# A change to a kernel

A Trainium2 kernel in Tile. Each change is traced through the code before it is run; then its result is given, and at the end why.

## The inputs

From the reference program:

~~~python
D_MODEL = 1024
BATCH = 1
SEQ = 2048
DEPTH = 1
D_MIX = 2 * D_MODEL
HEAD_DIM = 64
A_WIDTH = D_MIX // 4
A_HEADS = A_WIDTH // HEAD_DIM
B_WIDTH = D_MIX // 4
B_HEADS = B_WIDTH // HEAD_DIM
C_WIDTH = D_MIX // 2
C_HEADS = C_WIDTH // HEAD_DIM
CONV_A_WIDTH = 31
GMLP_CHUNK = 128
SSM_STATE = 128
SSM_GROUPS = 2
SSM_CONV = 4
SSD_CHUNK = 128
D_CONV_C = C_WIDTH + 2 * SSM_GROUPS * SSM_STATE
D_IN_PROJ = 2 * A_WIDTH + 2 * B_WIDTH + C_WIDTH + D_CONV_C + C_HEADS
D_FF = 4 * D_MODEL
EPS = 1e-5
kernel_name = "hybrid_conv_gmlp_ssd_trunk"
_first_inputs = setup_inputs
_narrow_inputs = setup_inputs
~~~

The reference program's inputs, by name, type and shape:

~~~text
x: float32 [1, 2048, 1024]
norm1_g: float32 [1, 1024]
w_in: float32 [1, 1024, 4624]
conv_a_w: float32 [1, 31, 512]
conv_a_b: float32 [1, 512]
ln_a_g: float32 [1, 512]
ln_a_b: float32 [1, 512]
ln_b_g: float32 [1, 512]
ln_b_b: float32 [1, 512]
w_spatial: float32 [1, 8, 128, 128]
b_spatial: float32 [1, 8, 128]
conv_c_w: float32 [1, 4, 1536]
conv_c_b: float32 [1, 1536]
dt_bias: float32 [1, 16]
a_log: float32 [1, 16]
d_skip: float32 [1, 16]
norm_c_g: float32 [1, 1024]
w_out: float32 [1, 2048, 1024]
norm2_g: float32 [1, 1024]
w_ff1: float32 [1, 1024, 4096]
w_ff2: float32 [1, 4096, 1024]
final_g: float32 [1024]
~~~

## The kernel

This version passes the check below. Parts that the changes do not touch are left out, as marked.

~~~python
from contextlib import ExitStack
import concourse.bass as bass
import concourse.tile as tile
from concourse import mybir
from concourse.masks import make_identity
from concourse._compat import with_exitstack
F32 = mybir.dt.float32
F32R = mybir.dt.float32r
AF = mybir.ActivationFunctionType
ALU = mybir.AluOpType
PSUM = bass.MemoryType.PSUM
DRAM = bass.MemoryType.DRAM
P = 128
S = 2048
D = 1024
T = 1024
NHALF = S // T
NB = T // 512
KT = D // P
NCH = T // P
EPS = 1e-5
A_OFF, U_OFF, V_OFF, Z_OFF, X_OFF, DT_OFF = 0, 1024, 1536, 2048, 3072, 4608
TAPS_A = 31
TAPS_C = 4
FB = 2
ORDER = ("a0 x8 x10 d0 x0 x1 a1 x2 x3 z0 z1 z2 z3 s0 a2 x9 x11 x4 x5 z4 a3 x6 x7 b0 b1 z5 b2 b3 z6 z7 s1",) * NHALF
RAWB = 4
EVAC, PRI_S, PRI_L, PRI_X = 600, 60, 150, 300
LAG_S, LAG_A1, LAG_A2, LAG_B1, LAG_B2, LAG_N, LAG_DT, LAG_H = 3000, 12000, 5000, 1000, 5000, 5000, 20000, 4000
LAG_I, LAG_E, LAG_X = 16000, 6000, -6000
# ... lines 31 to 37 left out
):
    nc = tc.nc
    x2 = x[0]
    out2 = out[0]
    win, wout, wff1, wff2 = w_in[0], w_out[0], w_ff1[0], w_ff2[0]
    def pool(stack, name, bufs=1, **kw):
        return stack.enter_context(tc.tile_pool(name=name, bufs=bufs, **kw))
    dram = pool(ctx, "dram", space=DRAM)
    y_d = [dram.tile([2 * D, T], F32, name=f"y_d{h}") for h in range(NHALF)]
    xbc_d = [dram.tile([1536, T], F32, name=f"xbc_d{h}") for h in range(NHALF)]
    zs_d = [dram.tile([D, T], F32, name=f"zs_d{h}") for h in range(NHALF)]
    acs_d = [dram.tile([P, P], F32, name=f"acs_d{h}") for h in range(NHALF)]
    x1_d = [dram.tile([T, D], F32, name=f"x1_d{h}") for h in range(NHALF)]
    h2_d = [dram.tile([D, T], F32, name=f"h2_d{h}") for h in range(NHALF)]
    const = pool(ctx, "const")
    opnd = pool(ctx, "opnd", bufs=KT * NB)
    mixers = ctx.enter_context(ExitStack())
    constm = pool(mixers, "constm")
    ssd = pool(mixers, "ssd", bufs=2, reuse_waits="tile")
    ph2 = ctx.enter_context(ExitStack())
    wp = pool(ph2, "wp", bufs=2, side="right", reuse_waits="tile")
    ph1 = ctx.enter_context(ExitStack())
    cv = pool(ph1, "cv", bufs=2, side="right", reuse_waits="tile")
    psb_stack = ctx.enter_context(ExitStack())
    psb = pool(psb_stack, "psb", bufs=2, space=PSUM)
    psa_stack = ctx.enter_context(ExitStack())
    psa = pool(psa_stack, "psa", bufs=2, space=PSUM, side="right")
    def hi_lo(name):
        return (opnd.tile([P, 512], F32R, tag="hi", name=f"hi_{name}"),
                opnd.tile([P, 512], F32R, tag="lo", name=f"lo_{name}"))
    ident = const.tile([P, P], F32, name="ident")
    make_identity(nc, ident)
    mhalf = const.tile([P, 16], F32, name="mhalf")
    nc.vector.memset(mhalf, -0.5)
    vecs = const.tile([P, 56], F32, name="vecs")
    N1, N2, NG, CAB, LAG, LAB, LBG, LBB, CCB = 0, 8, 16, 24, 28, 32, 36, 40, 44
    tri = constm.tile([P, P], F32, name="tri")
# ... lines 75 to 77 left out
    ones = constm.tile([P, P], F32, name="ones")
    nc.vector.memset(ones, 1.0)
    cen = constm.tile([P, P], F32, name="cen")
# ... lines 81 to 84 left out
    avg512 = constm.tile([P, 2], F32, name="avg512")
    nc.vector.memset(avg512, 1.0 / 512)
    caw = constm.tile([P, TAPS_A * 4], F32, name="caw")
    ccw = constm.tile([P, TAPS_C * 12], F32, name="ccw")
    dsk = constm.tile([P, 8], F32, name="dsk")
    dtb = constm.tile([P, 16], F32, name="dtb")
    sel = constm.tile([P, 16], F32, name="sel")
# ... lines 92 to 94 left out
    negA = constm.tile([P, 16], F32, name="negA")
    bsp = constm.tile([P, 4, P], F32, name="bsp")
    wsT = constm.tile([P, 8, P], F32, name="wsT")
    def setup_load(rows):
        st = cv.tile([P, P], F32, tag="sm", name="st", bufs=3)
        for r0, ap, m in rows:
            nc.scalar.dma_start(st[r0:r0 + m, :], ap)
        return st
    def setup_tr(st, n, dst):
        tp = psb.tile([P, 512], F32, tag="tr", name="tp")
        nc.tensor.transpose(out=tp[:, :n], in_=st[:n, :], identity=ident[:n, :n])
        nc.vector.tensor_copy(dst, tp[:, :n])
    def setup_first():
        setup_tr(setup_load([(0, norm1_g[0].rearrange("(r p) -> r p", p=P), 8)]), 8, vecs[:, 0:8])
    def setup_rest():
# ... lines 110 to 118 left out
        dbc = cv.tile([P, 16], F32, tag="v8", name="dbc")
# ... lines 120 to 126 left out
        wsp = cv.tile([P, 8, P], F32, tag="aa", name="wsp", bufs=1)
# ... lines 128 to 136 left out
    def setup_spatial(wsp):
        yield clk.pe + 1500
        for q in range(2):
            tp = psb.tile([P, 512], F32, tag="tr", name="tpw")
# ... lines 141 to 144 left out
        for q in range(2):
            tp = psb.tile([P, 512], F32, tag="tr", name="tpr")
# ... lines 147 to 155 left out
    clk = Clk()
    gens = []
    def V(n, after=0.0):
        clk.dve = max(clk.dve, clk.pe, after) + n / 0.96 + 70
        return clk.dve
    def A(n, after=0.0):
        clk.act = max(clk.act, clk.pe, after) + n / 1.2 + 150
        return clk.act
    def G(n, after=0.0):
        clk.pool = max(clk.pool, clk.pe, after) + n * 2.4 + 200
        return clk.pool
    def pump():
        for _ in range(8):
            moved = False
            for g in list(gens):
                if g[0] <= clk.pe:
                    moved = True
                    try:
                        g[0] = next(g[1])
                    except StopIteration:
                        gens.remove(g)
            if not moved:
                break
    def finish(keys):
        while any(g[2] in keys for g in gens):
            clk.pe = max(clk.pe, min(g[0] for g in gens if g[2] in keys))
            pump()
    def spawn(gen, key):
        gens.append([clk.pe, gen, key])
    def evac():
        return tc.high_priority(offset=EVAC)
    def split_w(pl, src, nk, ncol, tag, name, rk, bufs=2, rbufs=2, rpl=None):
        hi = pl.tile([P, nk, ncol], F32R, tag=tag + "hi", name=f"whi_{name}", bufs=bufs)
        lo = pl.tile([P, nk, ncol], F32R, tag=tag + "lo", name=f"wlo_{name}", bufs=bufs)
        sv = src.rearrange("(k p) c -> p k c", p=P)
        with evac():
            for k0 in range(0, nk, rk):
                raw = (rpl or pl).tile([P, rk, ncol], F32, tag=tag + "raw", name=f"wraw_{name}_{k0}", bufs=rbufs)
                nc.sync.dma_start(raw, sv[:, k0:k0 + rk, :])
                nc.scalar.copy(hi[:, k0:k0 + rk, :], raw)
                nc.vector.tensor_sub(lo[:, k0:k0 + rk, :], raw, hi[:, k0:k0 + rk, :].bitcast(F32))
                A(rk * ncol)
                V(rk * ncol)
        return hi, lo
    def mm3(pairs, n):
        for i, outs in enumerate(pairs):
            for j, (ps, (lh, ll), (rh, rl)) in enumerate(outs):
                nc.tensor.matmul(ps, lh, rh, start=(i == 0 and j == 0), stop=False)
                nc.tensor.matmul(ps, lh, rl, start=False, stop=False)
                nc.tensor.matmul(ps, ll, rh, start=False, stop=(i == n - 1 and j == len(outs) - 1))
                clk.pe += 3 * (109.0 if rh.shape[-1] <= 256 else 216.0)
            if i % 4 == 3:
                pump()
    def load_split(src, name, g=None):
        hi, lo = hi_lo(name)
        raw = const.tile([P, 512], F32, tag="raw", name=f"raw_{name}", bufs=RAWB)
        with evac():
            nc.sync.dma_start(raw, src)
            if g is None:
                nc.scalar.copy(hi, raw)
                nc.vector.tensor_sub(lo, raw, hi.bitcast(F32))
            else:
                nc.scalar.activation(hi, raw, AF.Copy, scale=g)
                nc.vector.scalar_tensor_tensor(lo, raw, g, hi.bitcast(F32), op0=ALU.mult, op1=ALU.subtract)
        A(512)
        V(512)
        return hi, lo
    def rstd_of(ss, n, scale, eps_first=True):
        nc.gpsimd.tensor_scalar(ss, ss, scale, EPS, op0=ALU.mult, op1=ALU.add)
        nc.gpsimd.tensor_tensor(ss, ss, mhalf[:, 0:n], op=ALU.pow)
        clk.pool += n * 170
        return G(n)
    prev = {}
    dts = {}
    ystat = constm.tile([P, NHALF * NCH * 2], F32, name="ystat")
    def ssd_load(h, c, g):
# ... lines 232 to 234 left out
        xch = ssd.tile([P, 6, P], F32, tag="xch", name=f"xch_{u}")
# ... lines 236 to 238 left out
        zs = ssd.tile([P, 4, P], F32, tag="zs", name=f"zs_{u}")
        nc.sync.dma_start(zs, zs_d[h].rearrange("(j p) t -> p j t", p=P)[:, 4 * g:4 * g + 4, tok])
        abc = ssd.tile([P, 8, P], F32, tag="abc", name=f"abc_{u}")
# ... lines 242 to 244 left out
    def ssd_s1(w, old):
# ... lines 246 to 249 left out
        tr = psb.tile([P, 512], F32, tag="tr", name=f"tr_{u}")
        nc.tensor.matmul(tr[:, 0:P], bT, cT, start=True, stop=True)
        nc.tensor.transpose(out=tr[:, P:2 * P], in_=bT, identity=ident)
        tx = psb.tile([P, 512], F32, tag="tr", name=f"tx_{u}")
# ... lines 254 to 258 left out
        cbm = ssd.tile([P, P], F32, tag="cbm", name=f"cbm_{u}")
        nc.vector.tensor_mul(cbm, tr[:, 0:P], tri)
        V(P)
        btok = ssd.tile([P, P], F32, tag="btok", name=f"btok_{u}")
        nc.scalar.copy(btok, tr[:, P:2 * P])
        A(P)
        xdt = ssd.tile([P, 512], F32, tag="xdt", name=f"xdt_{u}")
# ... lines 266 to 269 left out
        dec = ssd.tile([P, 16], F32, tag="dec", name=f"dec_{u}")
# ... lines 271 to 275 left out
        xdec = ssd.tile([P, 512], F32, tag="xdec", name=f"xdec_{u}", bufs=1)
# ... lines 277 to 279 left out
        e_t = ssd.tile([P, 8, P], F32, tag="e", name=f"e_{u}")
# ... lines 281 to 284 left out
        nc.scalar.activation(e_t, e_t, AF.Exp, scale=-1.0)
# ... lines 286 to 288 left out
        if not w["first"]:
            cx = ssd.tile([P, 4, P], F32, tag="cx", name=f"cx_{u}")
# ... lines 291 to 297 left out
    def ssd_s2(w):
        u, g, first, xdt, e_t, cx, xch = w["u"], w["g"], w["first"], w["xdt"], w["e"], w["cx"], w["xch"]
        if not first:
            op = psb.tile([P, 512], F32, tag="st", name=f"op_{u}", bufs=1)
# ... lines 302 to 308 left out
        yp = psb.tile([P, 512], F32, tag="y", name=f"yp_{u}", bufs=1)
# ... lines 310 to 315 left out
        y2 = ssd.tile([P, 4, P], F32, tag="y2", name=f"y2_{u}")
# ... lines 317 to 327 left out
        sq = ssd.tile([P, 4, P], F32, tag="sq", name=f"sq_{u}", bufs=1)
# ... lines 329 to 334 left out
    def ssd_state(w):
        u, g, first = w["u"], w["g"], w["first"]
        if not w["last"]:
            sp = psb.tile([P, 512], F32, tag="st", name=f"sp_{u}", bufs=1)
            nc.tensor.matmul(sp, w["btok"], w["xdec"], start=True, stop=True)
            clk.pe += 858
            if first:
                prev[g] = ssd.tile([P, 512], F32, tag=f"prev{g}", name=f"prev{g}", bufs=1)
# ... lines 343 to 350 left out
    def ssd_s3(w, tr):
        vp = tr[:, 2 * P:2 * P + 2]
        nc.tensor.matmul(vp, w["sq"][:, 0, :], avg512, start=True, stop=True)
        clk.pe += 212
        col = (w["h"] * 2 + w["g"]) * NCH + w["c"]
        nc.scalar.copy(ystat[:, col:col + 1], vp[:, 0:1])
        A(1)
    def ssd_half(h, g):
        units = [(c, g) for c in range(NCH)]
        n = len(units)
        ws = [ssd_load(h, *units[0])]
        yield clk.pe + (LAG_I if g else 6000)
        for i in range(n + 2):
# ... lines 364 to 370 left out
            with tc.high_priority(offset=PRI_S):
                if i < n:
                    ssd_s1(ws[i], old)
                elif old is not None:
                    ssd_s3(old, psb.tile([P, 512], F32, tag="tr", name=f"vp_{old['u']}"))
# ... lines 376 to 378 left out
    halo_a = constm.tile([P, 4, TAPS_A - 1], F32, name="halo_a")
    halo_c = constm.tile([P, 12, TAPS_C - 1], F32, name="halo_c")
    nc.vector.memset(halo_a, 0.0)
    nc.vector.memset(halo_c, 0.0)
    def norm1_load(h, nb, where):
        xs = []
        ss = constm.tile([P, 4], F32, tag="ss", name=f"ss_{h}_{nb}", bufs=2)
        for i, (pl, tag, n, bufs) in enumerate(where):
            r0 = h * T + nb * 512 + i * P
            parts = []
            junk = cv.tile([P, D], mybir.dt.bfloat16, tag="junk", name=f"junk_{h}_{nb}_{i}", bufs=1)
            for c0 in range(0, D, n):
                xt = pl.tile([P, n], F32, tag=tag, name=f"xt_{h}_{nb}_{i}_{c0}", bufs=bufs)
# ... lines 392 to 394 left out
                else:
                    s2 = constm.tile([P, 1], F32, tag="ssb", name=f"ssb_{h}_{nb}_{i}")
# ... lines 397 to 406 left out
    def norm1_tr(hT, xs, nb):
        hT[nb] = []
        for k in range(KT):
# ... lines 410 to 412 left out
            tp = pl.tile([P, 512], F32, tag=tag, name="tpx")
# ... lines 414 to 423 left out
    def proj(hT, w, n):
        if n == 1:
            finish([("h", 1)])
            mid()
        ps = psa.tile([P, 512], F32, tag="mm", name="mm")
        def pairs():
            for k in range(KT):
                while len(hT[n]) < min(KT, k + 3):
                    next(lead)
                yield [(ps, (w[0][:, k, :], w[1][:, k, :]), hT[n][k])]
        mm3(pairs(), KT)
        return ps
    def centred(src, name):
        with tc.high_priority(offset=PRI_L):
            return centred_(src, name)
    def centred_(src, name):
        pc = psa.tile([P, 512], F32, tag="ln", name=f"pc_{name}")
# ... lines 441 to 443 left out
        sq = cv.tile([P, 512], F32, tag="sq", name=f"sq_{name}")
        nc.scalar.activation(sq, pc, AF.Square)
        t = A(512)
        v8 = cv.tile([P, 8], F32, tag="v8", name=f"v8_{name}")
# ... lines 448 to 455 left out
    def gen_a(h, t, ht):
        while a_done[0] < 4 * h + t:
            yield clk.pe + 1000
        acc = cv.tile([P, T], F32, tag="aa", name=f"ca_{h}_{t}", bufs=1)
# ... lines 460 to 469 left out
        for n in range(NB):
# ... lines 471 to 474 left out
            tp = psa.tile([P, 512], F32, tag="ln", name=f"ta_{h}_{t}_{n}")
# ... lines 476 to 478 left out
            yt = cv.tile([P, 512], F32, tag="yt", name=f"ya_{h}_{t}_{n}")
# ... lines 480 to 483 left out
    def seg_a(h, hT, t):
# ... lines 485 to 487 left out
        ht = cv.tile([P, TAPS_A - 1 + T], F32, tag="ha", name=f"ht_{h}_{t}", bufs=2)
# ... lines 489 to 491 left out
        def gate(n):
            pg = proj(hT, wg, n)
            sgs[n] = cv.tile([P, 512], F32, tag="ev", name=f"sg_{h}_{t}_{n}", bufs=3)
            with evac():
                nc.scalar.activation(sgs[n], pg, AF.Sigmoid)
            A(512)
        def value(n):
            pv = proj(hT, wv, n)
            o = TAPS_A - 1 + n * 512
            with evac():
                nc.vector.tensor_mul(ht[:, o:o + 512], pv, sgs[n])
            V(512)
# ... lines 504 to 519 left out
    def gen_b(h, t, n, gv, ug):
# ... lines 521 to 523 left out
        pm = psa.tile([P, 512], F32, tag="ln", name="pm")
# ... lines 525 to 530 left out
        yt = cv.tile([P, 512], F32, tag="yt", name=f"yb_{h}_{t}_{n}")
# ... lines 532 to 538 left out
    def seg_b(h, hT, t):
# ... lines 540 to 542 left out
        for n in range(NB):
            pv = proj(hT, w, n)
            gv = cv.tile([P, 512], F32, tag="gv", name=f"gv_{h}_{t}_{n}", bufs=2)
# ... lines 546 to 550 left out
        for n in range(NB):
            pu = proj(hT, w, n)
            ug = cv.tile([P, 512], F32, tag="ev", name=f"ug_{h}_{t}_{n}", bufs=3)
# ... lines 554 to 556 left out
            spawn(gen_b(h, t, n, gvs[n], ug), ("b", h))
    def gen_x(h, j, cin, acc):
        for k in range(TAPS_C - 1):
            with tc.high_priority(offset=PRI_X):
                nc.vector.scalar_tensor_tensor(acc, cin[:, k:k + T], ccw[:, k * 12 + j:k * 12 + j + 1], acc,
                                               op0=ALU.mult, op1=ALU.add)
            V(T)
            yield clk.dve + LAG_X
        nc.scalar.activation(acc, acc, AF.Silu)
        A(T)
        nc.gpsimd.dma_start(xbc_d[h][j * P:(j + 1) * P, :], acc)
    def seg_x(h, hT, j):
        w = getw()
        for n in range(NB):
            ps = proj(hT, w, n)
            if n == 0:
                cin = cv.tile([P, TAPS_C - 1 + T], F32, tag="big", name=f"cin_{h}_{j}", bufs=4)
                acc = cv.tile([P, T], F32, tag="big", name=f"cc_{h}_{j}", bufs=4)
# ... lines 575 to 585 left out
    def gen_dt(h, drs):
        yield clk.act + 1500
        td = psa.tile([P, 512], F32, tag="ln", name="td")
# ... lines 589 to 592 left out
        sp = constm.tile([P, P], F32, tag="sp", name=f"sp{h}", bufs=2)
        nc.vector.tensor_add(sp.rearrange("p (c h) -> p c h", h=16), td[:, 0:P].rearrange("p (c h) -> p c h", h=16),
                             dtb.unsqueeze(1).to_broadcast([P, 8, 16]))
        e = cv.tile([P, P], F32, tag="sm", name="e", bufs=3)
        nc.scalar.activation(e, sp, AF.Abs)
        nc.scalar.activation(e, e, AF.Exp, scale=-1.0)
        l = cv.tile([P, P], F32, tag="sm", name="l", bufs=3)
        q = cv.tile([P, P], F32, tag="sm", name="q", bufs=3)
# ... lines 601 to 603 left out
        dz = cv.tile([P, P], F32, tag="sm2", name="dz", bufs=1)
# ... lines 605 to 611 left out
        da = cv.tile([P, P], F32, tag="sm", name="da", bufs=3)
# ... lines 613 to 616 left out
        pa = psa.tile([P, 512], F32, tag="ln", name="pa")
        nc.tensor.matmul(pa[:, 0:P], tri, da, start=True, stop=True)
        acs = constm.tile([P, P], F32, tag="acs", name=f"acs{h}", bufs=2)
# ... lines 620 to 622 left out
        pt = psa.tile([P, 512], F32, tag="ln", name="pt")
        nc.tensor.transpose(out=pt[:, 0:P], in_=acs, identity=ident)
        aT = cv.tile([P, P], F32, tag="sm", name="aT", bufs=3)
# ... lines 626 to 628 left out
    def seg_dt(h, hT):
        w = getw()
        drs = []
        for n in range(NB):
            if n == 1:
                finish([("h", 1)])
            ps = psa.tile([P, 512], F32, tag="mm", name="mm")
# ... lines 636 to 642 left out
            dr = cv.tile([P, 512], F32, tag="ev", name=f"dr_{h}_{n}", bufs=3)
# ... lines 644 to 648 left out
    def seg_z(h, hT, j):
        w = getw()
        for n in range(NB):
            ps = proj(hT, w, n)
            if (h, j) == (NHALF - 1, 7):
                zt = ssd.tile([P, 512], F32, tag="e", name=f"zt_{h}_{j}_{n}")
            else:
                zt = cv.tile([P, 512], F32, tag="ev", name=f"zt_{h}_{j}_{n}", bufs=3)
            with evac():
                nc.scalar.activation(zt, ps, AF.Silu)
            A(512)
            nc.gpsimd.dma_start(zs_d[h][j * P:(j + 1) * P, n * 512:n * 512 + 512], zt)
    ctx.enter_context(tc.manual_schedule(engines={mybir.EngineType.PE}))
    def wtile(h, off, t, nm):
        return split_w(wp, win[:, off + t * P:off + (t + 1) * P], KT, P, "w", f"{nm}{h}{t}", 4, 2, 3)
    steps = []
# ... lines 665 to 674 left out
    def prefetch():
        if wq:
            h, off, t, nm = wq.pop(0)
            if nm == "d":
                wd = wp.tile([P, KT, 32], F32, tag="whi", name=f"wdt{h}", bufs=2)
                nc.vector.memset(wd, 0.0)
                nc.sync.dma_start(wd[:, :, 0:16], win[:, off:off + 16].rearrange("(k p) c -> p k c", p=P))
                wpre.append(wd)
            else:
                wpre.append(wtile(h, off, t, nm))
    def getw():
        prefetch()
        return wpre.pop(0)
    mids = []
    def mid():
        while mids:
            mids.pop(0)()
    hTs = [[None, None] for _ in range(NHALF)]
    BIG = [(cv, "big", D, 4)] * 4
# ... lines 694 to 699 left out
    def next_half(h):
        spawn(norm1_tr(hTs[h], xs1, 0), ("h", 0))
    def first_y():
        finish([("a", 0), ("b", 0), ("s", 0)])
        ynext.append([load_y(0, 0, 0), None])
    ynext = []
    def load_y(h, kb, n):
        return [load_split(y_d[h][(kb * 8 + k) * P:(kb * 8 + k + 1) * P, n * 512:n * 512 + 512],
                           f"y{h}{kb}{k}{n}", None if kb == 0 else vecs[:, NG + k:NG + k + 1]) for k in range(8)]
# ... lines 709 to 735 left out
    ph1.close()
    wo = pool(ph2, "wo", bufs=2, side="right", reuse_waits="tile")
    ac = pool(ph2, "ac", bufs=2 * NCH, side="right", reuse_waits="tile")
    r2 = const.tile([P, NHALF * NCH], F32, name="r2")
    ssp = const.tile([P, NHALF * NCH, 4], F32, name="ssp")
    def gen_n2(h, c0, nq, acc):
        nc.sync.dma_start(x1_d[h][c0 * P:(c0 + 2) * P, nq * NQ:(nq + 1) * NQ].rearrange("(c p) d -> p c d", p=P), acc)
        yield clk.dve + LAG_N
        tp = psa.tile([P, 512], F32, tag="ln", name="tn2")
        for kk in range(2):
            for j in range(2):
                nc.tensor.transpose(out=tp[:, (kk * 2 + j) * P:(kk * 2 + j + 1) * P],
                                    in_=acc[:, j, kk * P:(kk + 1) * P], identity=ident)
        clk.pe += 430
        hs = wo.tile([P, 2, 2 * P], F32, tag="hs", name="hs", bufs=2)
        nc.scalar.copy(hs, tp.rearrange("p (k t) -> p k t", k=2))
        A(512)
        nc.gpsimd.dma_start(h2_d[h].rearrange("(k p) t -> p k t", p=P)[:, 2 * nq:2 * nq + 2, c0 * P:(c0 + 2) * P],
                            hs)
        col = h * NCH + c0
        for j in range(2):
            junk = wo.tile([P, NQ], mybir.dt.bfloat16, tag="junk", name="junk2", bufs=2)
            nc.scalar.activation(junk, acc[:, j, :], AF.Square, accum_out=ssp[:, col + j, nq:nq + 1])
            A(NQ)
        if nq == 3:
            rr = r2[:, col:col + 2]
            nc.vector.reduce_sum(rr, ssp[:, col:col + 2, :], axis=mybir.AxisListType.X)
            nc.vector.tensor_scalar(rr, rr, 1.0 / D, EPS, op0=ALU.mult, op1=ALU.add)
            nc.vector.reciprocal(rr, rr)
    NQ = 256
    NF = 4 * D // P
    ffa_stack = ctx.enter_context(ExitStack())
    def load_wo(h, kb, nq):
        return [split_w((wp, wo)[q], wout[kb * D + q * 512:kb * D + (q + 1) * 512, nq * NQ:(nq + 1) * NQ], 4, NQ, "w",
                        f"o{h}{kb}{nq}{q}", 2, 2, 3, wp) for q in range(2)]
    def load_h2(h, n):
        return [load_split(h2_d[h][k * P:(k + 1) * P, n * 512:n * 512 + 512], f"h2_{h}_{k}_{n}",
                           vecs[:, N2 + k:N2 + k + 1]) for k in range(KT)]
# ... lines 774 to 778 left out
    h2T = [[None, None] for _ in range(NHALF)]
    accs = {}
    def load_x(h, nq):
        for c in range(0, NCH, 2):
            a = ac.tile([P, 2, NQ], F32, tag="acc", name=f"x1_{h}_{c}_{nq}")
            nc.sync.dma_start(a, x2[h * T + c * P:h * T + (c + 2) * P, nq * NQ:(nq + 1) * NQ].rearrange(
                "(c p) d -> p c d", p=P))
            accs[h, c, nq] = a
    load_x(0, 0)
    for bi, (h, kb) in enumerate(blocks):
        if kb == 1:
            yr = const.tile([P, 2 * NCH], F32, tag="yr", name=f"yr{h}", bufs=2)
            nc.vector.tensor_copy(yr, ystat[:, h * 2 * NCH:(h + 1) * 2 * NCH])
            rstd_of(yr, 2 * NCH, 1.0)
        if bi == len(blocks) - 1:
            mixers.close()
            psb_stack.close()
            ffa = pool(ffa_stack, "ffa", bufs=2, reuse_waits="tile")
            ps3 = pool(ffa_stack, "ps3", bufs=4, space=PSUM, reuse_waits="tile")
        ynew = [None, None]
        def preload(n):
            if bi + 1 < len(blocks):
                h_, kb_ = blocks[bi + 1]
                if n == 0:
                    finish([("a", h_), ("b", h_)] if kb_ == 0 else [("s", h_)])
                ynew[n] = load_y(h_, kb_, n)
            else:
                h2T[0][n] = load_h2(0, n)
        for nq in range(4):
# ... lines 808 to 814 left out
            def operands(k, c):
                y = ys[c // 4][k]
                ts = slice(c % 4 * P, c % 4 * P + P)
                return (y[0][:, ts], y[1][:, ts]), (w[k // 4][0][:, k % 4, :], w[k // 4][1][:, k % 4, :])
            for c0 in range(0, NCH, 2):
# ... lines 820 to 822 left out
                ps = psa.tile([P, 512], F32, tag="mm", name="mmo")
# ... lines 824 to 829 left out
                else:
                    ps1 = psa.tile([P, 512], F32, tag="mm", name="mmo1")
# ... lines 832 to 845 left out
    w1q = [(h, f) for h in range(NHALF) for f in range(NF)]
    def load_w1(h, f):
        return split_w(ffa, wff1[:, f * P:(f + 1) * P], KT, P, "w1", f"f1_{h}_{f}", 4, 2, 3)
    w1n = load_w1(*w1q.pop(0))
    def ff1(h, f):
        nonlocal w1n
        w = w1n
        if w1q:
            w1n = load_w1(*w1q.pop(0))
        fhi = ffa.tile([P, T], F32R, tag="fhi", name=f"fhi_{h}_{f}", bufs=4)
        flo = ffa.tile([P, T], F32R, tag="flo", name=f"flo_{h}_{f}", bufs=4)
        for n in range(NB):
            sl = slice(n * 512, n * 512 + 512)
            ps = ps3.tile([P, 512], F32, tag="mm", name="f1")
            mm3([[(ps, (w[0][:, k, :], w[1][:, k, :]), h2T[h][n][k])] for k in range(KT)], KT)
            r = ffa.tile([P, 512], F32, tag="r", name="r")
            nc.scalar.activation(r, ps, AF.Relu)
            nc.scalar.activation(r, r, AF.Square)
            nc.scalar.copy(fhi[:, sl], r)
            nc.vector.tensor_sub(flo[:, sl], r, fhi[:, sl].bitcast(F32))
            if f == NF - 1 and h + 1 < NHALF:
                h2T[h + 1][n] = load_h2(h + 1, n)
        return fhi, flo
    head = [ff1(0, f) for f in range(FB)]
    finish([("n", 0), ("n", 1)])
    ph2.close()
    psa_stack.close()
    ffb = pool(ctx, "ffb", bufs=2, side="right", reuse_waits="tile")
    ps4 = pool(ctx, "ps4", bufs=4, space=PSUM, side="right", reuse_waits="tile")
    def ff2(h, fb, fts, accs):
        last = fb == NF // FB - 1
        w2 = [split_w(ffb, wff2[fb * FB * P:(fb + 1) * FB * P, nh * 512:nh * 512 + 512], FB, 512, "w2",
                      f"f2_{h}_{fb}_{nh}", FB) for nh in range(2)]
        for i in range(2 * NCH):
            c, nh = (i // 2, i % 2) if last else (i % NCH, i // NCH)
            w, ts, cs = w2[nh], slice(c * P, c * P + P), slice(nh * 512, nh * 512 + 512)
            ps = ps4.tile([P, 512], F32, tag="mm2", name="f2")
            mm3([[(ps, (fts[k][0][:, ts], fts[k][1][:, ts]), (w[0][:, k, :], w[1][:, k, :]))] for k in range(FB)],
                FB)
            with evac():
                nc.vector.scalar_tensor_tensor(accs[c][:, cs], ps, r2[:, h * NCH + c:h * NCH + c + 1], accs[c][:, cs],
                                               op0=ALU.mult, op1=ALU.add)
            if last:
                if nh == 0:
                    ss = const.tile([P, 2], F32, tag="ss2", name="ss3", bufs=2)
                junk = ffb.tile([P, 512], mybir.dt.bfloat16, tag="junk", name="junk3", bufs=2)
                nc.scalar.activation(junk, accs[c][:, cs], AF.Square, scale=D ** -0.5, accum_out=ss[:, nh:nh + 1])
                if nh == 1:
                    nc.gpsimd.tensor_scalar(ss[:, 1:2], ss[:, 1:2], ss[:, 0:1], EPS, op0=ALU.add, op1=ALU.add)
                    nc.gpsimd.tensor_tensor(ss[:, 1:2], ss[:, 1:2], mhalf[:, 0:1], op=ALU.pow)
                    for c0 in (0, 512):
                        o = accs[c][:, c0:c0 + 512]
                        nc.vector.scalar_tensor_tensor(o, o, ss[:, 1:2], fg[:, c0:c0 + 512], op0=ALU.mult, op1=ALU.mult)
                        nc.sync.dma_start(out2[h * T + c * P:h * T + (c + 1) * P, c0:c0 + 512], o)
    fg = ffb.tile([P, D], F32, name="fg", bufs=1)
    nc.sync.dma_start(fg, final_g.partition_broadcast(P))
    pending = None
    for h in range(NHALF):
        accs = []
        for c in range(NCH):
            a = ffb.tile([P, D], F32, tag="acc", name=f"fa_{h}_{c}", bufs=NCH)
            nc.sync.dma_start(a, x1_d[h][c * P:(c + 1) * P, :])
            accs.append(a)
        for fb in range(NF // FB):
            if h == 0 and fb == 0:
                pending = (0, 0, head, accs)
                continue
            cur = []
            for i in range(FB):
                cur.append(ff1(h, fb * FB + i))
                if i == (FB - 1 if fb == NF // FB - 1 else 0):
                    ff2(*pending)
            pending = (h, fb, cur, accs)
    ff2(*pending)
_INS = ['x', 'norm1_g', 'w_in', 'conv_a_w', 'conv_a_b', 'ln_a_g', 'ln_a_b', 'ln_b_g', 'ln_b_b',
        'w_spatial', 'b_spatial', 'conv_c_w', 'conv_c_b', 'dt_bias', 'a_log', 'd_skip', 'norm_c_g',
        'w_out', 'norm2_g', 'w_ff1', 'w_ff2', 'final_g']
_OUTS = [((1, S, D), 'float32')]
def kernel(**inputs):
# ... lines 925 to 931 left out
    for name in _INS:
        a = _np.ascontiguousarray(inputs[name])
        arrays[f"in_{name}_dram"] = a
        args.append(nc.dram_tensor(f"in_{name}_dram", a.shape, _mybir.dt.from_np(a.dtype), kind="ExternalInput").ap())
    for i, (shape, dtype) in enumerate(_OUTS):
        dt = _mybir.dt.from_np(_np.dtype(dtype))
        args.append(nc.dram_tensor(f"out_{i}_dram", shape, dt, kind="ExternalOutput").ap())
# ... lines 939 to 944 left out
~~~

## The check

Each version is built for the chip and then run in the instruction-level simulator with its race detector on. The run must end, and the outputs must be finite and agree with the reference within bounds. A version can fail by a data race, a semaphore race, a deadlock, NaN or inf, wrong values, a read of memory that it has not written, or a refusal by the build. The simulator fills memory that was never written with NaN and refuses most reads of bytes that still belong to an earlier tile. Tile gives a tile its slot at its first write; tiles of one tag take their slots in the order in which the code first writes them, while other ready work may be reordered; a deadlock over slots is found when the kernel is built.

## Change 1, to the kernel above

~~~diff
--- before.py
+++ after.py
@@ -748,7 +748,9 @@
                                     in_=acc[:, j, kk * P:(kk + 1) * P], identity=ident)
         clk.pe += 430
         hs = wo.tile([P, 2, 2 * P], F32, tag="hs", name="hs", bufs=2)
-        nc.scalar.copy(hs, tp.rearrange("p (k t) -> p k t", k=2))
+        for kk in range(2):
+            nc.scalar.activation(hs[:, kk, :], tp[:, kk * 2 * P:(kk + 1) * 2 * P], AF.Copy,
+                                 scale=vecs[:, N2 + 2 * nq + kk:N2 + 2 * nq + kk + 1])
         A(512)
         nc.gpsimd.dma_start(h2_d[h].rearrange("(k p) t -> p k t", p=P)[:, 2 * nq:2 * nq + 2, c0 * P:(c0 + 2) * P],
                             hs)
@@ -764,19 +766,87 @@
             nc.vector.reciprocal(rr, rr)
     NQ = 256
     NF = 4 * D // P
-    ffa_stack = ctx.enter_context(ExitStack())
+    NP = 7
+    NPAIR = NF // 2
+    t_d = [dram.tile([4, D // 2, 512], F32, name=f"t_d{h}") for h in range(NHALF)]
+    f_d = [dram.tile([NP, 2 * D, 512], F32, name=f"f_d{h}") for h in range(NHALF)]
+    w2t_d = dram.tile([4, 2 * D, D // 2], F32, name="w2t_d")
+    TI = {1: 0, 3: 1, 4: 2, 6: 3}
+    def prep_x(h, ks=range(4)):
+        for k in ks:
+            b = []
+            for kk, th in ((k, 0), (k, 1), (k + 4, 0), (k + 4, 1)):
+                r = ffa.tile([P, 512], F32, tag="raw", name=f"xb_{h}_{kk}_{th}", bufs=8)
+                nc.sync.dma_start(r, h2_d[h][kk * P:(kk + 1) * P, th * 512:th * 512 + 512])
+                b.append(r)
+            sums4(b, t_d[h], k, f"x{h}{k}", nc.gpsimd)
+    def sums4(b, dst, k, nm, eng):
+        b11, b12, b21, b22 = b
+        t = [ffa.tile([P, 512], F32, tag="s", name=f"t{q}_{nm}", bufs=4) for q in range(4)]
+        nc.gpsimd.tensor_sub(t[1], b12, b11)
+        eng.tensor_sub(t[0], b22, t[1])
+        nc.gpsimd.tensor_sub(t[2], b22, b12)
+        nc.gpsimd.tensor_sub(t[3], b21, t[0])
+        for q in range(4):
+            nc.sync.dma_start(dst[q, k * P:(k + 1) * P, :], t[q])
+        return t
+    def split_to(raw, hi, lo):
+        nc.scalar.copy(hi, raw)
+        nc.vector.tensor_sub(lo, raw, hi.bitcast(F32))
+    XS = {}
+    def load_xi(h, q):
+        pl, bufs = (opnd, KT * NB) if q < 4 else (xb[0], 12)
+        out_ = []
+        for k in range(4):
+            hi = pl.tile([P, 512], F32R, tag="hi", name=f"xhi_{h}_{q}_{k}", bufs=bufs)
+            lo = pl.tile([P, 512], F32R, tag="lo", name=f"xlo_{h}_{q}_{k}", bufs=bufs)
+            raw = const.tile([P, 512], F32, tag="raw", name=f"xr_{h}_{q}_{k}", bufs=RAWB)
+            if q in TI:
+                src = t_d[h][TI[q], k * P:(k + 1) * P, :]
+            else:
+                kk, th = {0: (k, 0), 2: (k + 4, 0), 5: (k + 4, 1)}[q]
+                src = h2_d[h][kk * P:(kk + 1) * P, th * 512:th * 512 + 512]
+            with evac():
+                nc.sync.dma_start(raw, src)
+                split_to(raw, hi, lo)
+            out_.append((hi, lo))
+        XS[h, q] = out_
+    WR, WS = {}, {}
+    def load_w1(h, j):
+        blk = {}
+        for c in range(2):
+            for kh in range(2):
+                r = ffa.tile([P, 4, P], F32, tag="raw", name=f"w1_{h}_{j}_{c}{kh}", bufs=8)
+                nc.sync.dma_start(r, wff1[kh * 512:kh * 512 + 512, (2 * j + c) * P:(2 * j + c + 1) * P].rearrange(
+                    "(k p) c -> p k c", p=P))
+                blk[c, kh] = r
+        a11, a12, a21, a22 = blk[0, 0], blk[0, 1], blk[1, 0], blk[1, 1]
+        s1, s2, s3, s4 = [ffa.tile([P, 4, P], F32, tag="s", name=f"ws{q}_{h}_{j}", bufs=4) for q in range(4)]
+        nc.gpsimd.tensor_add(s1, a21, a22)
+        nc.gpsimd.tensor_sub(s2, s1, a11)
+        nc.gpsimd.tensor_sub(s3, a11, a21)
+        nc.gpsimd.tensor_sub(s4, a12, s2)
+        WR[h, j] = [a11, s2, a12, s1, s3, s4, a22]
+    def split_w1(h, j, q):
+        hi = ffa.tile([P, 4, P], F32R, tag="hi", name=f"w1hi_{h}_{j}_{q}", bufs=5)
+        lo = ffa.tile([P, 4, P], F32R, tag="lo", name=f"w1lo_{h}_{j}_{q}", bufs=5)
+        split_to(WR[h, j][q], hi, lo)
+        WS[h, j, q] = (hi, lo)
+    def mm3c(ps, pairs, start, stop=True):
+        for i, ((lh, ll), (rh, rl)) in enumerate(pairs):
+            last = stop and i == len(pairs) - 1
+            nc.tensor.matmul(ps, lh, rh, start=start and i == 0, stop=False, skip_group_check=True)
+            nc.tensor.matmul(ps, lh, rl, start=False, stop=False, skip_group_check=True)
+            nc.tensor.matmul(ps, ll, rh, start=False, stop=last, skip_group_check=True)
+            clk.pe += 3 * 227.0
     def load_wo(h, kb, nq):
         return [split_w((wp, wo)[q], wout[kb * D + q * 512:kb * D + (q + 1) * 512, nq * NQ:(nq + 1) * NQ], 4, NQ, "w",
                         f"o{h}{kb}{nq}{q}", 2, 2, 3, wp) for q in range(2)]
-    def load_h2(h, n):
-        return [load_split(h2_d[h][k * P:(k + 1) * P, n * 512:n * 512 + 512], f"h2_{h}_{k}_{n}",
-                           vecs[:, N2 + k:N2 + k + 1]) for k in range(KT)]
     ys = ynext[0]
     blocks = [(h, kb) for h in range(NHALF) for kb in range(2)]
     wq2 = [(h, kb, nq) for h, kb in blocks for nq in range(4)]
     wn = load_wo(*wq2.pop(0))
     ys[1] = load_y(0, 0, 1)
-    h2T = [[None, None] for _ in range(NHALF)]
     accs = {}
     def load_x(h, nq):
         for c in range(0, NCH, 2):
@@ -793,8 +863,10 @@
         if bi == len(blocks) - 1:
             mixers.close()
             psb_stack.close()
-            ffa = pool(ffa_stack, "ffa", bufs=2, reuse_waits="tile")
-            ps3 = pool(ffa_stack, "ps3", bufs=4, space=PSUM, reuse_waits="tile")
+            ffa = pool(ctx, "ffa", bufs=2, reuse_waits="tile")
+            ps3 = pool(ctx, "ps3", bufs=4, space=PSUM, reuse_waits="tile")
+            finish([("n", 0)])
+            prep_x(0)
         ynew = [None, None]
         def preload(n):
             if bi + 1 < len(blocks):
@@ -803,7 +875,8 @@
                     finish([("a", h_), ("b", h_)] if kb_ == 0 else [("s", h_)])
                 ynew[n] = load_y(h_, kb_, n)
             else:
-                h2T[0][n] = load_h2(0, n)
+                for q in (2 * n, 2 * n + 1):
+                    load_xi(0, q)
         for nq in range(4):
             w = wn
             if wq2:
@@ -843,80 +916,221 @@
                     spawn(gen_n2(h, c0, nq, acc), ("n", h))
         preload(1)
         ys = ynew
-    w1q = [(h, f) for h in range(NHALF) for f in range(NF)]
-    def load_w1(h, f):
-        return split_w(ffa, wff1[:, f * P:(f + 1) * P], KT, P, "w1", f"f1_{h}_{f}", 4, 2, 3)
-    w1n = load_w1(*w1q.pop(0))
-    def ff1(h, f):
-        nonlocal w1n
-        w = w1n
-        if w1q:
-            w1n = load_w1(*w1q.pop(0))
-        fhi = ffa.tile([P, T], F32R, tag="fhi", name=f"fhi_{h}_{f}", bufs=4)
-        flo = ffa.tile([P, T], F32R, tag="flo", name=f"flo_{h}_{f}", bufs=4)
-        for n in range(NB):
-            sl = slice(n * 512, n * 512 + 512)
-            ps = ps3.tile([P, 512], F32, tag="mm", name="f1")
-            mm3([[(ps, (w[0][:, k, :], w[1][:, k, :]), h2T[h][n][k])] for k in range(KT)], KT)
-            r = ffa.tile([P, 512], F32, tag="r", name="r")
-            nc.scalar.activation(r, ps, AF.Relu)
-            nc.scalar.activation(r, r, AF.Square)
-            nc.scalar.copy(fhi[:, sl], r)
-            nc.vector.tensor_sub(flo[:, sl], r, fhi[:, sl].bitcast(F32))
-            if f == NF - 1 and h + 1 < NHALF:
-                h2T[h + 1][n] = load_h2(h + 1, n)
-        return fhi, flo
-    head = [ff1(0, f) for f in range(FB)]
-    finish([("n", 0), ("n", 1)])
-    ph2.close()
-    psa_stack.close()
-    ffb = pool(ctx, "ffb", bufs=2, side="right", reuse_waits="tile")
-    ps4 = pool(ctx, "ps4", bufs=4, space=PSUM, side="right", reuse_waits="tile")
-    def ff2(h, fb, fts, accs):
-        last = fb == NF // FB - 1
-        w2 = [split_w(ffb, wff2[fb * FB * P:(fb + 1) * FB * P, nh * 512:nh * 512 + 512], FB, 512, "w2",
-                      f"f2_{h}_{fb}_{nh}", FB) for nh in range(2)]
-        for i in range(2 * NCH):
-            c, nh = (i // 2, i % 2) if last else (i % NCH, i // NCH)
-            w, ts, cs = w2[nh], slice(c * P, c * P + P), slice(nh * 512, nh * 512 + 512)
-            ps = ps4.tile([P, 512], F32, tag="mm2", name="f2")
-            mm3([[(ps, (fts[k][0][:, ts], fts[k][1][:, ts]), (w[0][:, k, :], w[1][:, k, :]))] for k in range(FB)],
-                FB)
+    LEADW, LEAD1, LEADX, LEAD2 = 6, 3, 5, 2
+    seq1 = [(h, j, q) for h in range(NHALF) for j in range(NPAIR) for q in range(NP)]
+    bank, st = {}, {}
+    xb, fwp, ps4 = [], [], []
+    def ahead1(n):
+        for m, f in ((n + LEADW, load_w1), (n + LEAD1, split_w1)):
+            if 0 <= m < len(seq1):
+                h, j, q = seq1[m]
+                if f is split_w1:
+                    f(h, j, q)
+                elif q == 0:
+                    f(h, j)
+        if 0 <= n + LEADX < len(seq1):
+            h, j, q = seq1[n + LEADX]
+            if h > 0 and j == 0:
+                load_xi(h, q)
+    def relu2(src, nm):
+        f = fwp[0].tile([P, 512], F32, tag="ft", name=f"f_{nm}", bufs=5)
+        r = fwp[0].tile([P, 512], F32, tag="r", name=f"r_{nm}", bufs=2)
+        nc.scalar.activation(r, src, AF.Relu)
+        nc.scalar.activation(f, r, AF.Square)
+        return f
+    def ff1(n):
+        h, j, q = seq1[n]
+        nm = f"{h}_{j}"
+        if q in (0, 1, 4):
+            pp, tag = (ps4[0], "mm2") if q == 4 else (ps3, "mm")
+            bank["ababcbc"[q]] = pp.tile([P, 512], F32, tag=tag, name=f"f1{q}_{nm}")
+        ps = bank["ababcbc"[q]]
+        w = WS.pop((h, j, q))
+        mm3c(ps, [((w[0][:, k, :], w[1][:, k, :]), XS[h, q][k]) for k in range(4)], q in (0, 1, 4))
+        def acc(tag):
+            st[tag] = ffa.tile([P, 512], F32, tag=tag, name=f"{tag}_{nm}", bufs=2)
+            return st[tag]
+        def store(i, t):
+            nc.sync.dma_start(f_d[h][i, j * P:(j + 1) * P, :], t)
+        def fsum(i):
+            return fwp[0].tile([P, 512], F32, tag="fs", name=f"fs{i}_{nm}", bufs=4)
+        with evac():
+            if q == 0:
+                nc.scalar.copy(acc("p1"), ps)
+            elif q == 1:
+                nc.vector.tensor_add(acc("u2"), st["p1"], ps)
+            elif q == 2:
+                st["f11"] = relu2(ps, "a" + nm)
+            elif q == 3:
+                nc.vector.tensor_add(acc("v"), st["p1"], ps)
+            else:
+                t = st[("v", "p1", "u2")[q - 4]]
+                nc.vector.tensor_add(t, t, ps)
+        if q == 2:
+            store(0, st["f11"])
+        elif q == 4:
+            st["f22"] = relu2(st["v"], "b" + nm)
+            store(6, st["f22"])
+        elif q == 5:
+            f11, f22, f21 = st["f11"], st["f22"], relu2(st["p1"], "c" + nm)
+            s1, s2, s3 = fsum(0), fsum(1), fsum(2)
+            nc.gpsimd.tensor_add(s1, f21, f22)
+            nc.gpsimd.tensor_sub(s2, s1, f11)
+            nc.gpsimd.tensor_sub(s3, f11, f21)
+            store(3, s1)
+            store(1, s2)
+            store(4, s3)
+            st["s2"] = s2
+        elif q == 6:
+            f12 = relu2(st["u2"], "d" + nm)
+            store(2, f12)
+            s4 = fsum(3)
+            nc.gpsimd.tensor_sub(s4, f12, st["s2"])
+            store(5, s4)
+    for n in range(-LEADW, 0):
+        ahead1(n)
+    xbs = ctx.enter_context(ExitStack())
+    for n in range(len(seq1)):
+        if n == 2:
+            finish([("n", 0), ("n", 1)])
+            ph2.close()
+            psa_stack.close()
+            xb.append(pool(xbs, "xb", bufs=12, side="right", reuse_waits="tile"))
+            fwp.append(pool(xbs, "fw", bufs=2, side="right", reuse_waits="tile"))
+            ps4.append(pool(ctx, "ps4", bufs=4, space=PSUM, side="right", reuse_waits="tile"))
+            for q in (4, 5, 6):
+                load_xi(0, q)
+        ahead1(n)
+        if n % NP == 3 and n // NP in (3, 5, 7, 9):
+            prep_x(1, (n // NP // 2 - 1,))
+        ff1(n)
+    xbs.close()
+    f2p = pool(ctx, "f2p", side="right", reuse_waits="tile")
+    seq2 = [(h, q, k) for h in range(NHALF) for q in range(NP) for k in range(NPAIR)]
+    AB = {}
+    def raw2(nm, src):
+        r = ffa.tile([P, 512], F32, tag="raw", name=nm, bufs=8)
+        nc.sync.dma_start(r, src)
+        return r
+    def w2_block(kh, dh, j, nm):
+        return raw2(f"w2_{nm}_{kh}{dh}", wff2[(2 * j + kh) * P:(2 * j + kh + 1) * P, dh * 512:dh * 512 + 512])
+    def ahead2(u):
+        if u >= len(seq2):
+            return
+        h, q, k = seq2[u]
+        nm = f"{h}_{q}_{k}"
+        ra = const.tile([P, 512], F32, tag="raw", name=f"fr_{nm}", bufs=RAWB)
+        nc.sync.dma_start(ra, f_d[h][q, k * P:(k + 1) * P, :])
+        tsl = slice(k * P, (k + 1) * P)
+        def sm(i):
+            return ffa.tile([P, 512], F32, tag="s", name=f"w2t{i}_{nm}", bufs=4)
+        if q in (0, 2, 5):
+            rb = w2_block(*{0: (0, 0), 2: (1, 0), 5: (1, 1)}[q], k, nm)
+        elif h > 0 or q == 3:
+            rb = raw2(f"w2t_{nm}", w2t_d[TI[q], tsl, :])
+        elif q == 1:
+            b11, b12, b22 = w2_block(0, 0, k, nm), w2_block(0, 1, k, nm), w2_block(1, 1, k, nm)
+            t1, rb = sm(1), sm(0)
+            nc.gpsimd.tensor_sub(t1, b12, b11)
+            nc.vector.tensor_sub(rb, b22, t1)
+            nc.sync.dma_start(w2t_d[1, tsl, :], t1)
+        elif q == 4:
+            b12, b22 = w2_block(0, 1, k, nm), w2_block(1, 1, k, nm)
+            rb = sm(2)
+            nc.gpsimd.tensor_sub(rb, b22, b12)
+        else:
+            b21, t2 = w2_block(1, 0, k, nm), raw2(f"w2t_{nm}", w2t_d[0, tsl, :])
+            rb = sm(3)
+            nc.gpsimd.tensor_sub(rb, b21, t2)
+        if h == 0 and q in (1, 4, 6):
+            nc.sync.dma_start(w2t_d[TI[q], tsl, :], rb)
+        ab = []
+        for i, r in enumerate((ra, rb)):
+            pl, bufs, sfx = (ffa, 5, "") if i == 0 or u < 2 else (f2p, 5, "2")
+            hi = pl.tile([P, 512], F32R, tag="hi" + sfx, name=f"f2hi{i}_{nm}", bufs=bufs)
+            lo = pl.tile([P, 512], F32R, tag="lo" + sfx, name=f"f2lo{i}_{nm}", bufs=bufs)
+            split_to(r, hi, lo)
+            ab.append((hi, lo))
+        AB[u] = ab
+    fg = f2p.tile([P, D], F32, name="fg", bufs=1)
+    nc.sync.dma_start(fg, final_g.partition_broadcast(P))
+    banks, acc2, ss = {}, {}, {}
+    def x1_in(h, th, dh, c):
+        t = f2p.tile([P, 512], F32, tag="xin", name=f"xin_{h}_{th}{dh}{c}", bufs=4)
+        r0 = (th * 4 + c) * P
+        nc.sync.dma_start(t, x1_d[h][r0:r0 + P, dh * 512:dh * 512 + 512])
+        return t
+    def r2_of(h, th, c):
+        i = h * NCH + th * 4 + c
+        return r2[:, i:i + 1]
+    def residual(t, h, th, dh, c):
+        nc.vector.scalar_tensor_tensor(t, t, r2_of(h, th, c), x1_in(h, th, dh, c), op0=ALU.mult, op1=ALU.add)
+    def squares(t, h, th, dh, c):
+        if (h, th, c) not in ss:
+            ss[h, th, c] = f2p.tile([P, 2], F32, tag="ss3", name=f"ss_{h}_{th}{c}", bufs=10)
+        junk = f2p.tile([P, 512], mybir.dt.bfloat16, tag="junk", name=f"junk_{h}_{th}{dh}{c}", bufs=2)
+        nc.scalar.activation(junk, t, AF.Square, scale=D ** -0.5, accum_out=ss[h, th, c][:, dh:dh + 1])
+    def final(h, th, c, halves):
+        s_ = ss[h, th, c]
+        nc.gpsimd.tensor_scalar(s_[:, 1:2], s_[:, 1:2], s_[:, 0:1], EPS, op0=ALU.add, op1=ALU.add)
+        nc.gpsimd.tensor_tensor(s_[:, 1:2], s_[:, 1:2], mhalf[:, 0:1], op=ALU.pow)
+        r0 = h * T + (th * 4 + c) * P
+        for dh in (0, 1):
+            o = halves[dh]
+            nc.vector.scalar_tensor_tensor(o, o, s_[:, 1:2], fg[:, dh * 512:dh * 512 + 512],
+                                           op0=ALU.mult, op1=ALU.mult)
+            nc.sync.dma_start(out2[r0:r0 + P, dh * 512:dh * 512 + 512], o)
+    def evict2(h, q):
+        for c in range(4):
+            ps = banks["ababcbc"[q]][c]
+            nm = f"{h}_{c}"
+            def acc(tag):
+                acc2[tag, c] = f2p.tile([P, 512], F32, tag="acc2", name=f"{tag}2_{nm}", bufs=17)
+                return acc2[tag, c]
+            p1, u2, v = (acc2.get((t, c)) for t in ("p1", "u2", "v"))
             with evac():
-                nc.vector.scalar_tensor_tensor(accs[c][:, cs], ps, r2[:, h * NCH + c:h * NCH + c + 1], accs[c][:, cs],
-                                               op0=ALU.mult, op1=ALU.add)
-            if last:
-                if nh == 0:
-                    ss = const.tile([P, 2], F32, tag="ss2", name="ss3", bufs=2)
-                junk = ffb.tile([P, 512], mybir.dt.bfloat16, tag="junk", name="junk3", bufs=2)
-                nc.scalar.activation(junk, accs[c][:, cs], AF.Square, scale=D ** -0.5, accum_out=ss[:, nh:nh + 1])
-                if nh == 1:
-                    nc.gpsimd.tensor_scalar(ss[:, 1:2], ss[:, 1:2], ss[:, 0:1], EPS, op0=ALU.add, op1=ALU.add)
-                    nc.gpsimd.tensor_tensor(ss[:, 1:2], ss[:, 1:2], mhalf[:, 0:1], op=ALU.pow)
-                    for c0 in (0, 512):
-                        o = accs[c][:, c0:c0 + 512]
-                        nc.vector.scalar_tensor_tensor(o, o, ss[:, 1:2], fg[:, c0:c0 + 512], op0=ALU.mult, op1=ALU.mult)
-                        nc.sync.dma_start(out2[h * T + c * P:h * T + (c + 1) * P, c0:c0 + 512], o)
-    fg = ffb.tile([P, D], F32, name="fg", bufs=1)
-    nc.sync.dma_start(fg, final_g.partition_broadcast(P))
-    pending = None
-    for h in range(NHALF):
-        accs = []
-        for c in range(NCH):
-            a = ffb.tile([P, D], F32, tag="acc", name=f"fa_{h}_{c}", bufs=NCH)
-            nc.sync.dma_start(a, x1_d[h][c * P:(c + 1) * P, :])
-            accs.append(a)
-        for fb in range(NF // FB):
-            if h == 0 and fb == 0:
-                pending = (0, 0, head, accs)
-                continue
-            cur = []
-            for i in range(FB):
-                cur.append(ff1(h, fb * FB + i))
-                if i == (FB - 1 if fb == NF // FB - 1 else 0):
-                    ff2(*pending)
-            pending = (h, fb, cur, accs)
-    ff2(*pending)
+                if q == 0:
+                    nc.scalar.copy(acc("p1"), ps)
+                elif q == 1:
+                    nc.vector.tensor_add(acc("u2"), p1, ps)
+                elif q == 2:
+                    o = acc("o")
+                    nc.vector.scalar_tensor_tensor(o, ps, r2_of(h, 0, c), x1_in(h, 0, 0, c),
+                                                   op0=ALU.mult, op1=ALU.add)
+                elif q == 3:
+                    nc.vector.tensor_add(acc("v"), p1, ps)
+                else:
+                    t, th = ((v, 1), (p1, 0), (u2, 1))[q - 4]
+                    nc.vector.scalar_tensor_tensor(t, ps, r2_of(h, th, c), t, op0=ALU.mult, op1=ALU.add)
+            if q == 1:
+                residual(acc2["u2", c], h, 1, 0, c)
+            elif q == 2:
+                squares(acc2["o", c], h, 0, 0, c)
+            elif q == 3:
+                residual(acc2["v", c], h, 1, 1, c)
+                residual(p1, h, 0, 1, c)
+            elif q == 4:
+                squares(v, h, 1, 1, c)
+            elif q == 5:
+                squares(p1, h, 0, 1, c)
+                final(h, 0, c, (acc2["o", c], p1))
+            elif q == 6:
+                squares(u2, h, 1, 0, c)
+                final(h, 1, c, (u2, v))
+    for u in range(LEAD2):
+        ahead2(u)
+    for u, (h, q, k) in enumerate(seq2):
+        ahead2(u + LEAD2)
+        if k == 0 and q in (0, 1, 4):
+            pp, tag = (ps4[0], "mm2") if q == 1 else (ps3, "mm")
+            banks["abxxc"[q]] = [pp.tile([P, 512], F32, tag=tag, name=f"f2{q}_{h}_{c}") for c in range(4)]
+        (ah, al), b_ = AB.pop(u)
+        for c in range(4):
+            ts = slice(c * P, c * P + P)
+            ps = banks["ababcbc"[q]][c]
+            mm3c(ps, [((ah[:, ts], al[:, ts]), b_)], k == 0 and q in (0, 1, 4), k == NPAIR - 1)
+        if k == NPAIR - 1:
+            evict2(h, q)
 _INS = ['x', 'norm1_g', 'w_in', 'conv_a_w', 'conv_a_b', 'ln_a_g', 'ln_a_b', 'ln_b_g', 'ln_b_b',
         'w_spatial', 'b_spatial', 'conv_c_w', 'conv_c_b', 'dt_bias', 'a_log', 'd_skip', 'norm_c_g',
         'w_out', 'norm2_g', 'w_ff1', 'w_ff2', 'final_g']
~~~

### Trace

1. The diff in order.
 - `gen_n2`: `hs` filled by two ScalarE activations with per-partition scale `vecs[:, N2+2*nq+kk]`.
 - New DRAM tiles `t_d`, `f_d`, `w2t_d`; new `prep_x`, `sums4`, `split_to`, `load_xi`, `load_w1`, `split_w1`, `mm3c`; `load_h2`, `h2T` removed.
 - Last block: `ffa`/`ps3` enter `ctx`; `finish([("n",0)])`, `prep_x(0)`; `preload` loads `XS[0,0..3]`.
 - FF1: seven products per pair, `ps3` tag "mm", `ps4` tag "mm2", pools `xb`, `fw`.
 - FF2: seven products of 16 steps, pool `f2p`, `evict2`, `final`.

2. Is the norm2 gain applied to the right rows? `tp` holds `(kk*2+j)*P`, so `tp[:, kk*2*P:(kk+1)*2*P]` is feature block `2*nq+kk`, both token blocks. The store goes to `2*nq:2*nq+2`, and the column is `N2+2*nq+kk`. The removed `load_h2` applied `N2+k` to the same rows, so the gain is applied exactly once. ScalarE reads PSUM and writes SBUF, which is legal.

3. FF1 algebra. `sums4`: t1=b12-b11, t0=b22-t1, t2=b22-b12, t3=b21-t0. `TI` gives q1→t0, q3→t1, q4→t2, q6→t3. `WR=[a11,s2,a12,s1,s3,s4,a22]`. Products: q0 a11·b11, q1 s2·t0, q2 a12·b21, q3 s1·t1, q4 s3·t2, q5 s4·b22, q6 a22·t3.
 - Bank a after q2: C11.
 - `u2`=p1+P(q1). `v`=p1+P(q1)+P(q3), then +P(q4)=C22.
 - `p1` at q5 adds bank b=P(q1)+P(q3)+P(q5): C12.
 - `u2` at q6 adds bank c=P(q4)+P(q6): C21, since t3 has the opposite sign of the usual T4.
 These are the Winograd identities.

4. Does accumulation survive a closed group? Bank a gets `start` at q0 and none at q2. The Trainium skill (PSUM) says `last_mm` has no effect and engine reads do not touch the written bits. Each tile owns a whole bank, so no other `first_mm` clears those bits; q2, q3, q5, q6 add. The read of bank a at q0 (`nc.scalar.copy(acc("p1"), ps)`) and the q2 matmul touch the same tile, an overlap that Tile orders.

5. FF1 to FF2 names. The FF2 left operand is F transposed, so f21 (token half 1, first row block) is C12: `relu2(st["p1"])`. f12 is C21: `relu2(st["u2"])`. Stores: 0 f11, 1 s2, 2 f12, 3 s1, 4 s3, 5 s4, 6 f22, all seven written for j 0..15, rows up to 2048, the full `2*D`.

6. W2 side at h=0: q1 writes `w2t_d[1]`=t1 and `w2t_d[0]`=T2; q3 reads `[1]`; q4 writes `[2]`; q6 reads `[0]` and writes `[3]`. At h=1 the four are read by `TI[q]`. Every read has an earlier writer of the same rows.

7. `evict2`. `u2` is scaled and gets x1(th1,dh0) at q1, then takes r2·bank c at q6. `p1` is first used for `v` at q3, then residual (0,1), then r2·bank b at q5. `v` gets (1,1) and finishes at q4; `o` is (0,0). `final(0)` has `(o,p1)`, `final(1)` has `(u2,v)`, in dh order 0,1. Both columns of each `ss` are written: th0 at q2/q5, th1 at q4/q6. Nothing is scaled twice.

8. Operand slots. `opnd` has 16 hi and 16 lo. `preload(0)` takes 8 and `preload(1)` 8, the counts of the removed `load_h2`; where `preload(0)` is called is left out. q4..6 take 12 of `xb`'s 12. For h=1, `load_xi(1,q)` is issued at n=107+q, while `XS[0,q]` is last used at n=105+q. The release is already in the code.

9. Can tag "s" or "raw" lock? `load_w1(j+1)` is issued at n=7j+1 and needs all four "s"; the last old one leaves by `split_w1(j,5)` at 7j+2, on ScalarE/VectorE. That split needs a hi slot of 5, freed by matmul (j,0), which does not depend on GpSimd work for j+1.
 `prep_x(1)` at n=7j+3 is harder: its "s" tiles wait for splits up to (j+1,5), coded at 7j+9. Those need matmul (j+1,0), whose bank needs only evictions of j-1. Suppose GpSimd holds the fs sums of j behind it. `ft` has 5 slots, and f11(j), f22(j), f21(j), f12(j), f11(j+1) fit; f22(j+1) comes at 7j+11, after that split. Stores held behind the t stores are not needed earlier either.
 "raw": the a22 split of j is at 7j+3, ahead of `prep_x`. So j+1's four plus prep's four make 8. The fourth load of j+2 may wait for prep, and prep needs none of it. No cycle forms.

10. First and last trips. n=-6 loads pair 0, and n=-3 splits (0,0,0). n=0,1 use only `ps3` and `ffa`. At n=2 `xb`, `fw` and `ps4` open before `ff1(2)` needs `fwp[0]`. `prep_x(1)` covers k=0..3 at n//7=3,5,7,9, before n=108 reads `t_d[1]`; `finish` of ("n",1) at n=2 precedes it. `prep_x(0)` follows `finish([("n",0)])`.

11. FF2 slots. q0 takes four "mm", q1 four "mm2". q4 takes four "mm" again after bank a's last read at q2's eviction, with q3 between. h=1 q0 waits on q6's eviction. "acc2" is 16 live plus 1, and h=0's tiles end in output DMAs independent of h=1. `ahead2`: ffa hi holds 2+2+1=5 at u=2, and u=3 is issued after matmul 0.

12. Space per partition. const about 9,440, opnd 65,536, ffa 16,384+8,192+20,480+12,288=57,344, xb 49,152, fw 22,528: about 204,000 of about 212,800. PSUM is 4+4 banks. Some const lines may be hidden, but about 9 KB remains.

13. Legality. VectorE adds take one PSUM input each. GpSimd touches only SBUF. The SBUF inputs start at partition 0. Matmul outputs are 512 fp32, one bank. `skip_group_check` is a builder argument on which the Trainium skill does not say anything.

14. Weighing. No fault was found. The riskiest access is the accumulation at q2/q3/q5/q6 onto banks already read, closed by `start and i == 0` with start only for q in (0, 1, 4). Next is `prep_x(1)` sharing "s", closed by the five `ft` and five hi slots. Rounding of the seven-product form stays near fp32 thanks to the hi/lo split. The forecast is that the version passes.

Verdict before the run: it passes the check (chance of passing: 80 in 100).

### Result

The version passed the check. It also gave the right result on a Trainium2 chip.

## Why change 1 passed

A near version produced NaN or inf:

~~~text
NonfiniteError: t_d1_8402 has 65536 nan elements, 100%
~~~

From that version to this one:

~~~diff
--- before.py
+++ after.py
@@ -773,6 +773,6 @@
     w2t_d = dram.tile([4, 2 * D, D // 2], F32, name="w2t_d")
     TI = {1: 0, 3: 1, 4: 2, 6: 3}
-    def prep_x(h):
-        for k in range(4):
+    def prep_x(h, ks=range(4)):
+        for k in ks:
             b = []
             for kk, th in ((k, 0), (k, 1), (k + 4, 0), (k + 4, 1)):
@@ -1002,4 +1002,6 @@
                 load_xi(0, q)
         ahead1(n)
+        if n % NP == 3 and n // NP in (3, 5, 7, 9):
+            prep_x(1, (n // NP // 2 - 1,))
         ff1(n)
     xbs.close()
~~~

For the second half, FF1 takes four of its seven right operands from `t_d[1]`: `load_xi(1, q)` with q in `TI` (1, 3, 4, 6) reads `t_d[h][TI[q], k * P:(k + 1) * P, :]`. The only writer of those bytes is `sums4`, called by `prep_x(1, ...)`.

The loop calls it at `n % NP == 3 and n // NP in (3, 5, 7, 9)`, that is n = 24, 38, 52, 66. The argument `n // NP // 2 - 1` gives k = 0, 1, 2, 3, so all four row blocks of all four sums are written. The first read is coded at n = 108, from `n + LEADX` = 113, which is (1, 0, 1). The `h2_d[1]` rows that `prep_x` reads are complete by then, because `finish([("n", 0), ("n", 1)])` runs at n = 2.

The near version had `prep_x(h)` and the call `prep_x(0)`, but none for half 1. Its message names `t_d1` with 65536 NaN elements, 100%. That is 128 × 512, one whole block of a `load_xi` read; likely the first, q = 1 and k = 0, since the message gives no slice. The deciding rule is the check's: memory never written holds NaN.

The trace in hindsight. Step 10 decided it: it places the `prep_x(1)` calls for k = 0..3 before n = 108 and after the `finish` at n = 2. Step 10 is false in "use only ps3 and ffa": `ff1(0)` and `ff1(1)` also read `XS[0, q]`, held in `opnd`. Step 7 is false in "`p1` is first used for `v` at q3": q = 1 already reads it in `nc.vector.tensor_add(acc("u2"), p1, ps)`. Neither changes the outcome. Step 8 left the place of `preload(0)` open, and step 12 allowed for unseen const lines; the pass settles both, as well as `skip_group_check` in step 13 and the slot argument of step 9. The chip run gave the right result with accumulation onto banks already read.

To carry over. When a change splits work by halves and passes operands through DRAM tiles made per half, list for each half the call that writes every row block and check that it is coded before the first prefetch that reads it.
